# A change to a kernel

A Trainium2 kernel in raw Bass. Each change is traced through the code before it is run; then its result is given, and at the end why.

## The inputs

From the reference program:

~~~python
D_MODEL = 2048
BATCH = 1
SEQ = 256
DEPTH = 1
DEC_BATCH = 8
DEC_SEQ = 4
PAST_LEN = 1024
PAGE_SIZE = 128
MLSTM_HEADS = 8
MLSTM_DH = 128
MLSTM_W = MLSTM_HEADS * MLSTM_DH
MLSTM_CHUNK = 64
MOBA_HEADS = 8
MOBA_DH = 128
MOBA_W = MOBA_HEADS * MOBA_DH
MOBA_BLOCK = 256
MOBA_TOPK = 3
MOBA_QCHUNK = 32
N_MEM = 256
XATTN_HEADS = 4
XATTN_DH = 128
XATTN_W = XATTN_HEADS * XATTN_DH
D_FF = -(-8 * D_MODEL // (3 * 256)) * 256
NORM_EPS = 1e-6
IN_SPLITS = (MLSTM_W, MLSTM_W, MLSTM_W, MLSTM_W, 2 * MLSTM_HEADS, MOBA_W, MOBA_W, MOBA_W, D_MODEL, D_MODEL)
IN_WIDTH = sum(IN_SPLITS)
IN_OFFSETS = tuple(sum(IN_SPLITS[:i + 1]) for i in range(len(IN_SPLITS) - 1))
kernel_name = 'hybrid_mlstm_moba_xattn_decode_step'
~~~

The reference program's inputs, by name, type and shape:

~~~text
x_prompt: float32 [1, 256, 2048]
x_sample: float32 [8, 4, 2048]
cache_k: float32 [1, 80, 128, 8, 128]
cache_v: float32 [1, 80, 128, 8, 128]
cache_mem_k: float32 [1, 8, 256, 4, 128]
cache_mem_v: float32 [1, 8, 256, 4, 128]
state_C: float32 [1, 8, 8, 128, 128]
state_n: float32 [1, 8, 8, 128]
state_m: float32 [1, 8, 8]
page_table: int32 [8, 8]
mem_prompt: float32 [1, 256, 2048]
norm_mix: float32 [1, 2048]
w_in: float32 [1, 2048, 11280]
b_if: float32 [1, 16]
mh_gain: float32 [1, 1024]
w_proj_m: float32 [1, 1024, 2048]
w_proj_a: float32 [1, 1024, 2048]
w_out: float32 [1, 2048, 2048]
norm_xattn: float32 [1, 2048]
norm_mem: float32 [1, 2048]
w_xq: float32 [1, 2048, 512]
w_xk: float32 [1, 2048, 512]
w_xv: float32 [1, 2048, 512]
w_xo: float32 [1, 512, 2048]
norm_ffn: float32 [1, 2048]
w_ffn_gate: float32 [1, 2048, 5632]
w_ffn_up: float32 [1, 2048, 5632]
w_ffn_down: float32 [1, 5632, 2048]
norm_final: float32 [2048]
~~~

## The kernel

This version passes the check below. Parts that the changes do not touch are left out, as marked.

~~~python
import numpy as np
import concourse.bass as bass
from concourse import mybir
from contextlib import ExitStack
F32 = mybir.dt.float32
F32R = mybir.dt.float32r
I32 = mybir.dt.int32
ACT = mybir.ActivationFunctionType
ALU = mybir.AluOpType
AX = mybir.AxisListType.X
ds = bass.ds
P = 128
D = 2048
KT = D // P
TP, NB, TS = 256, 8, 4
NS = NB * TS
NT = TP + NS
H, DH = 8, 128
XH = 4
# ... lines 20 to 22 left out
MEM = 256
FH = FF // P // 2
FU = FH // 2
OWN = NS - TS
NEG = -1e30
EPS = 1e-6
SCALE = float(DH) ** -0.5
# ... lines 30 to 38 left out
def constants():
    at = np.arange(P)
# ... lines 41 to 70 left out
class Phase:
# ... lines 72 to 84 left out
    def slot(self, u):
        return self.slots[u]
# ... lines 87 to 94 left out
    def conv(self, i, c):
        return i * self.convs + (self.conv0 + c)
    def half(self, c):
        return (self.conv0 + c) % 2
    def bank(self, t):
        return (self.tile0 + t) % 2
    def evacs(self, i, t):
        return i * (self.tiles // 2) + (self.tile0 + t) // 2
def wait(eng, sem, value):
    if not (isinstance(value, int) and value <= 0):
        eng.wait_ge(sem, value)
# ... lines 106 to 111 left out
        self.eng, self.sem, self.base, self.k, self.i, self.per = eng, sem, 0, 0, 0, 0
# ... lines 113 to 120 left out
    def run(self, ins):
        ins.then_inc(self.sem, 1)
        self.k += 1
    def sync(self):
        self.eng.wait_ge(self.sem, self.i * self.per + (self.base + self.k))
def build(nc, a, o):
# ... lines 127 to 144 left out
    p_up, p_dn = [], []
# ... lines 146 to 149 left out
    with ctx:
        arena_at = (nc.sbuf_base + 31) // 32 * 32
        top = [arena_at]
        def at(name, shape, offset, dt=F32):
            return nc.alloc_sbuf_tensor_at(name, shape, dt, offset=offset)
        def put(name, shape, dt=F32):
            off = top[0]
            n = 4 * int(np.prod(shape[1:]))
            top[0] = off + (n + 31) // 32 * 32
            assert top[0] <= nc.sbuf_usable_end, (name, top[0])
            return at(name, shape, off, dt)
        def sem(name):
            return ctx.enter_context(nc.semaphore(name))
        raw = [put(f"raw{s}", [P, UNIT]) for s in range(SLOTS)]
# ... lines 164 to 170 stand in the diff
        gains = put("gains", [P, 88])
        bif = put("b_if", [16, 1])
        K = {}
        off = 0
        for name, w in CONST.items():
            K[name] = blob[:, off:off + w]
# ... lines 177 to 186 left out
        top[0] = free0
        first_scratch = norm_scratch(0, ("sq", "tmp", "ms", "r", "u"))
        top[0] = ha0
        htmp = put("m_htmp", [P, 2, NT])
        gT = at("m_gT", [16, NT], ha0)
        arow = at("m_arow", [H, 2, NT], ha0)
        gtok = put("m_gtok", [P, 3, 16])
        lf, btok, atok, m0tok, mt = [put(f"m_{n}", [P, 3, H]) for n in ("lf", "b", "a", "m0", "mt")]
        aT = put("m_aT", [H, NT])
# ... lines 196 to 213 left out
        top[0] = s0
# ... lines 215 to 224 left out
        top[0] = s0 + 4 * (2 * H * NS + H * P)
# ... lines 226 to 234 left out
        top[0] = s0
# ... lines 236 to 238 left out
        top[0] = s0
        memT = put("c_memT", [P, KT, MEM])
        behind = top[0]
        later_scratch = norm_scratch(1, ("sq", "tmp"))
        top[0] = free0
# ... lines 244 to 246 left out
        top[0] = s0
# ... lines 248 to 250 left out
        top[0] = free0
        xrow = at("c_rows", [P, 2, XH * DH], free0)
        xP, xPT = put("c_P", [P, XH, 2, MEM]), put("c_PT", [P, XH, 2 * MEM])
        octx = put("c_ctx", [P, XH, NT])
        ctxh, ctxl = put("c_ctx_hi", [P, XH, NT], F32R), put("c_ctx_lo", [P, XH, NT], F32R)
        xmx, xsm = put("c_max", [P, XH, 2]), put("c_sum", [P, XH, 2])
        smx, ssm = put("c_smax", [P, 2]), put("c_ssum", [P, 2])
        xKT = [put(f"c_KT{n}", [P, 4, P]) for n in range(2)]
        assert top[0] <= s0
        top[0] = behind
        xq = put("c_qT", [P, XH, NT])
        xDP, xPTs = put("c_Ps", [P, 2, MEM]), put("c_PTs", [P, 4, P])
        xqpad = put("c_qpad", [P, NB, XH * (NS + TS)])
        top[0] = free0
# ... lines 265 to 271 stand in the diff
        ML_DVE, MO_DVE = 38, 7
        sqb = X[:].rearrange("p h c -> p (h c)")[:, 0:768].rearrange("p (r h c) -> p r h c", r=3, h=2)
        def sems(prefix, names):
            return [sem(prefix + n) for n in names.split()]
        const_in, ones_set, params_in, outs = sems("", "const_in ones_set params_in small_outputs_stored")
        landed = [sem(f"raw_landed{s}") for s in range(SLOTS)]
        slot_read = [sem(f"slot_read{s}") for s in range(SLOTS)]
        hi_ready, gemm_done = sems("", "hi_ready gemm_done")
        evac_done = [sem(f"evac_done{b}") for b in range(2)]
        tp_done, tp_even, tp_odd, gains_t, gains_set = sems("", "tp_done tp_even_copied tp_odd_copied gains_transposed gains_set")
# ... lines 282 to 289 stand in the diff
            "w_ready qc_copied k_transposed k_copied glast_psum glast_exponents wend_ready sw_ready sw_transposed swt_copied "
            "tq_ready kw_ready vexp_ready numerators numerators_copied squares meansq rstd h_scaled "
            "h_transposed tmp_ready h_hi h_lo c_added cp_ready c_decayed c_in c_stored cp_stored v_transposed v_copied "
            "n_ready n_transposed n_out_ready")
        (a_s1, a_x, a_p, a_pn, a_ptr, a_ptc, a_pv, a_tmp, a_hi, a_lo, a_ktr, a_kc, a_vtr, a_vc, a_ks, a_vs, a_vcp) = sems(
            "a_", "scores x_ready p_ready p_scaled p_transposed pt_copied pv tmp_ready h_hi h_lo k_transposed k_copied "
            "v_transposed v_copied k_stored v_stored v_sample_copied")
        (d_tab, d_pg, d_q, d_tr, d_ss, d_kta, d_ktd, d_sc, d_sm, d_p, d_pn, d_ptr, d_ptc, d_pva, d_pvb, d_va, d_vb, d_ht, d_h,
         d_hi, d_lo) = sems("d_", "table_in pages_in q_ready k_transposed scores_done k_copied_even k_copied_odd scores_of_batch "
# ... lines 299 to 311 stand in the diff
            return raw[s][:].rearrange("p (k c) -> p k c", c=256)[:, :, j * P:(j + 1) * P]
        def like(half, src):
            k, c = src.shape[1:]
            return half[:].rearrange("p k c -> p (k c)")[:, 0:k * c].rearrange("p (k c) -> p k c", c=c)
        def tok3(bank):
            return bank[:, 0:384].rearrange("p (r c) -> p r c", c=P)
# ... lines 318 to 321 left out
        def _(sp):
            sp.dma_start(blob[:], a["blob"]).then_inc(const_in, 16)
            def load(ph, i, u, dst, src):
                s = ph.slot(u)
                hold(sp, slot_read[s], ph.reads(i, u))
                sp.dma_start(dst, src).then_inc(landed[s], 16)
# ... lines 328 to 403 left out
            for f in range(2):
                with sp.Fori(0, FH // 2) as i:
                    load(p_up[f], i, 0, full(p_up[f], 0), w_g[:, :, ds(i * 256 + f * FH * P, 256)])
                    load(p_up[f], i, 1, full(p_up[f], 1), w_u[:, :, ds(i * 256 + f * FH * P, 256)])
                with sp.Fori(0, 8) as i:
# ... lines 409 to 414 stand in the diff
            nc.gpsimd.memset(m0tok[:], 0.0).then_inc(m_zero, 1)
            for buf in (gtok, gm, wend, hs):
# ... lines 417 to 421 left out
            def load_c(i):
                for hh in range(2):
                    gp.dma_start(C0[:, hh, :, :], cs[:, ds(2 * i + hh, 1), :, :].rearrange("k h b v -> k (h b) v")).then_inc(m_c0in, 16)
# ... lines 425 to 441 left out
            gp.wait_ge(m_no, 2)
            gp.dma_start(o["m_prompt"].rearrange("l b h -> (l b) h"), mt[P - 1:P, 1, :]).then_inc(outs, 16)
            gp.dma_start(o["m_sample"].rearrange("l b h -> (l b) h"), mt[TS - 1:NS:TS, 2, :]).then_inc(outs, 16)
            gp.dma_start(o["n_sample"].rearrange("l b h d -> (l b h) d"), noutS[:]).then_inc(outs, 16)
            gp.dma_start(o["n_prompt"].rearrange("l b h d -> (l b h) d"), noutP[:]).then_inc(outs, 16)
            def store_kv(i, ready, stored, st, op, os_):
                hold(gp, ready, i + 1)
                for t in range(2):
                    gp.dma_start(op[0, 0, t * P:(t + 1) * P, ds(2 * i, 2), :], st[:, t, :, :]).then_inc(stored, 16)
                gp.dma_start(os_.rearrange("l b t h d -> (l b t) h d")[:, ds(2 * i, 2), :], st[0:NS, 2, :, :]).then_inc(stored, 16)
            with gp.Fori(0, 4) as i:
                store_kv(i, a_vc, a_vs, vst, o["v_prompt"], o["v_sample"])
                nc.gpsimd.tensor_copy(Vs[:, ds(2 * i, 2), :], vst[0:NS, 2, :, :]).then_inc(a_vcp, 1)
                store_kv(i, a_kc, a_ks, kst, o["k_prompt"], o["k_sample"])
            gp.wait_ge(c_kvc, 4)
# ... lines 457 to 470 stand in the diff
            gp.wait_ge(a_vs, 16 * 12)
            gp.wait_ge(outs, 64)
        @block.scalar
        def _(act):
            ac = Chain(act, ach)
            def hi(ph, i, u, c, src):
                act.wait_ge(landed[ph.slot(u)], ph.landed(i, u))
                wait(act, gemm_done, ph.conv(i, c - 1))
                nc.scalar.activation(like(wh[ph.half(c)], src), src, ACT.Copy).then_inc(hi_ready, 1)
            def norm(q, src, n):
                sq, _, nms, nr, nu = later_scratch if q else first_scratch
                for k in range(0, KT, 2):
                    wait(act, sq_used, KT * q + k - 3)
                    nc.scalar.activation(sq[:, k % 4, 0:n], src[:, k, :], ACT.Square).then_inc(sq_ready, 1)
                act.wait_ge(ms_ready, q + 1)
                nc.scalar.activation(nu[:, 0:n], nms[:, 0:n], ACT.Ln).then_inc(ln_ready, 1)
                act.wait_ge(ln_ready, q + 1)
                nc.scalar.activation(nr[:, 0:n], nu[:, 0:n], ACT.Exp, scale=-0.5).then_inc(r_ready, 1)
            def norm_hi(q, n, g_, dst):
                ntmp = (later_scratch if q else first_scratch)[1]
                act.wait_ge(nt_ready, 4 * q + g_ + 1)
                nc.scalar.activation(dst[:, 4 * g_:4 * g_ + 4, 0:n], ntmp[:, g_ % 2, :, 0:n], ACT.Copy).then_inc(nh_ready, 1)
            for n in (0, 2, 4, 6, 8):
                act.wait_ge(tp_done, n + 1)
                if n < 8:
                    t, k4 = n // 4, n % 4
                    nc.scalar.activation(xT[:, 4 * k4:4 * k4 + 4, t * P:(t + 1) * P],
                                         B[2 + n % 4][:].rearrange("p (k c) -> p k c", c=P), ACT.Copy).then_inc(tp_even, 1)
                else:
                    nc.scalar.activation(xT[:, :, TP:NT], B[2][:].rearrange("p (k c) -> p k c", c=NS), ACT.Copy).then_inc(tp_even, 1)
            act.wait_ge(tp_even, 5)
            act.wait_ge(tp_odd, 4)
            hi(p_gate, 0, 0, 0, gate_src)
            norm(0, xT, NT)
            for g_ in range(4):
                norm_hi(0, NT, g_, xh)
# ... lines 507 to 518 stand in the diff
                src = G[p_ml.bank(t)][:, 0:NT]
                if u == 3:
                    ins = nc.scalar.activation(mo[:, hh, :], src, ACT.Exp, scale=-1.0)
                else:
                    ins = nc.scalar.activation((mv, mq, mk)[u][:, hh, :], src, ACT.Copy, scale=SCALE if u == 2 else 1.0)
                ins.then_inc(evac_done[p_ml.bank(t)], 1)
            def ml_attn(p, j):
                if j == 0:
                    act.wait_ge(m_g, p + 1)
                    nc.scalar.activation(wprev[:], wprev[:], ACT.Exp).then_inc(m_em, 1)
                    nc.scalar.activation(emm[:], emm[:], ACT.Exp).then_inc(m_em, 1)
                    for hh in range(2):
                        nc.scalar.activation(X[:, hh, 0:P], X[:, hh, 0:P], ACT.Exp, bias=ng[:, 0, hh:hh + 1])
                        nc.scalar.activation(X[:, hh, P:384], X[:, hh, P:384], ACT.Exp, bias=ng[:, 1, hh:hh + 1])
                        nc.scalar.activation(X[0:32, hh, 384:416], X[0:32, hh, 384:416], ACT.Exp,
                                             bias=ng[0:32, 2, hh:hh + 1]).then_inc(m_w, 1)
# ... lines 535 to 584 left out
            def mo_evac(i, t):
# ... lines 586 to 588 left out
                scale = SCALE if u == 1 else 1.0
# ... lines 590 to 647 left out
            def a_copy(dst, src):
                return nc.scalar.activation(dst, src, ACT.Copy)
# ... lines 650 to 687 left out
            for n in (0, 2, 4, 6):
                act.wait_ge(tp_done, 9 + n + 1)
                t, k4 = n // 4, n % 4
# ... lines 691 to 712 left out
            for j in range(2, 8):
                mem_hi(j)
                mem_evac(j - 2)
                if j == 4:
                    act.wait_ge(evac_done[0], p_mem.evacs(0, (0 + p_mem.tile0) % 2))
                    act.wait_ge(evac_done[1], p_mem.evacs(0, (1 + p_mem.tile0) % 2))
# ... lines 719 to 726 left out
            for n in range(4):
                act.wait_ge(c_kvt, n + 1)
                a_copy((mVt, mKt)[n // 2][:, n % 2, :], B[2 + n][:]).then_inc(c_kvc, 1)
            for j in range(2, 6):
                if j < 4:
                    xq_hi(j)
# ... lines 733 to 754 stand in the diff
                hi(p_xo, 0, j // 2, j, xo_src(j))
            act.wait_ge(c_xo, 4)
            act.wait_ge(c_out, 64)
            hi(p_up[0], 0, 0, 0, src256(p_up[0].slot(0), 0))
            norm(3, xT, NT)
            for g_ in range(4):
                norm_hi(3, NT, g_, xh)
            def up_evac(f, i, t):
                ph = p_up[f]
                act.wait_ge(gemm_done, ph.conv(i, t + 1))
                a_copy(fg[:, t, :], G[ph.bank(t)][:, 0:NT])
                nc.scalar.activation(fe[:, t, :], G[ph.bank(t)][:, 0:NT], ACT.Exp, scale=-1.0).then_inc(evac_done[ph.bank(t)], 1)
            def up_hi(f, i):
                act.wait_ge(f_a, i * 2 + (2 + f * FH))
                a_copy(fah[:, ds(i * 2, 2), :], fa[:]).then_inc(f_hi, 1)
# ... lines 770 to 777 left out
            for f in range(2):
                up_body(f, 0, True)
                with act.Fori(1, FH // 2) as i:
                    up_body(f, i, False)
                def dn_hi(i, j):
                    hi(p_dn[f], i, j // 2, j, src256(p_dn[f].slot(j // 2), j % 2)[:, 0:FU])
                dn_hi(0, 0)
# ... lines 785 to 800 stand in the diff
            def lo(ph, i, u, c, src):
                dve.wait_ge(hi_ready, ph.conv(i, c + 1))
                nc.vector.tensor_tensor(like(wl[ph.half(c)], src), src, like(wh[ph.half(c)], src).bitcast(F32),
                                        ALU.subtract).then_inc(slot_read[ph.slot(u)], 1)
            def norm(q, src, n, lo_first=None):
                sq, _, nms, nr, nu = later_scratch if q else first_scratch
                for k in range(1, KT, 2):
                    wait(dve, sq_used, KT * q + k - 3)
                    nc.vector.tensor_tensor(sq[:, k % 4, 0:n], src[:, k, :], src[:, k, :], ALU.mult).then_inc(sq_odd, 1)
                if lo_first:
                    lo_first()
                dve.wait_ge(sq_used, KT * (q + 1))
                nc.vector.tensor_scalar(nms[:, 0:n], B[2][:, 0:n], 1.0 / D, EPS, ALU.mult, ALU.add).then_inc(ms_ready, 1)
                dve.wait_ge(r_ready, q + 1)
                dve.wait_ge(ms_ready, q + 1)
                dc.run(nc.vector.tensor_tensor(nu[:, 0:n], nr[:, 0:n], nr[:, 0:n], ALU.mult))
                dc.sync()
                dc.run(nc.vector.tensor_tensor(nu[:, 0:n], nu[:, 0:n], nms[:, 0:n], ALU.mult))
                dc.sync()
                dc.run(nc.vector.tensor_scalar(nu[:, 0:n], nu[:, 0:n], -0.5, 1.5, ALU.mult, ALU.add))
                dc.sync()
                dc.run(nc.vector.tensor_tensor(nr[:, 0:n], nr[:, 0:n], nu[:, 0:n], ALU.mult))
                dc.sync()
            def norm_x(q, src, gain, n, g_):
                _, ntmp, _, nr, _ = later_scratch if q else first_scratch
# ... lines 826 to 846 left out
            for n in (1, 3, 5, 7):
                dve.wait_ge(tp_done, n + 1)
                t, k4 = n // 4, n % 4
                nc.vector.tensor_copy(xT[:, 4 * k4:4 * k4 + 4, t * P:(t + 1) * P],
                                      B[2 + n % 4][:].rearrange("p (k c) -> p k c", c=P)).then_inc(tp_odd, 1)
            dve.wait_ge(gains_t, 1)
            nc.vector.tensor_copy(gains[:], B[6][:, 0:88]).then_inc(gains_set, 1)
            nc.vector.tensor_copy(n0T[:], B[7][:, 0:64]).then_inc(gains_set, 1)
            dve.wait_ge(gains_set, 2)
            dve.wait_ge(tp_even, 5)
# ... lines 857 to 880 stand in the diff
            nnv = nnew[:].rearrange("p (b h) -> p h b", h=H)
            def ml_arow(p):
                for hh in range(2):
                    nc.vector.tensor_scalar(arow[:, hh, :], aT[:], ident[0:H, ds(2 * p + hh, 1)], None, ALU.mult).then_inc(m_arow, 1)
            def vexp_of(hh):
                nc.vector.tensor_tensor(vexp[:], mV[0:32, 2, hh, 0:P].unsqueeze(1).broadcast_to([32, NB, P]),
                                        wsel[:, hh, :].unsqueeze(2).broadcast_to([32, NB, P]), ALU.mult).then_inc(m_vx, 1)
# ... lines 888 to 1149 left out
            def add_to_x(ph, i, t, conv, m):
                dve.wait_ge(gemm_done, ph.conv(i, conv + 1))
                nc.vector.tensor_tensor(xT[:, m, :], xT[:, m, :], G[ph.bank(t)][:, 0:NT].unsqueeze(1), ALU.add).then_inc(evac_done[ph.bank(t)], 1)
# ... lines 1153 to 1161 left out
            for n in (1, 3, 5, 7):
                dve.wait_ge(tp_done, 9 + n + 1)
                t, k4 = n // 4, n % 4
# ... lines 1165 to 1189 left out
            for j in range(2, 8):
                mem_lo(j)
                if j == 4:
                    for b in range(2):
                        dve.wait_ge(evac_done[b], p_mem.evacs(0, (b + p_mem.tile0) % 2))
                    norm(2, xT, NT)
                if j > 4:
                    norm_step(2, xT, 16, NT, j - 5, xh, xl)
            xq_lo(0)
            norm_step(2, xT, 16, NT, 3, xh, xl)
            for j in range(1, 4):
                xq_lo(j)
            for b in range(2):
# ... lines 1203 to 1209 stand in the diff
            nc.vector.tensor_copy(xqpad[:].rearrange("p b (h c) -> p b h c", c=NS + TS)[:, :, :, 0:TS],
# ... lines 1211 to 1232 stand in the diff
            for u in range(2):
                dve.wait_ge(c_spv, u + 1)
                nc.vector.tensor_copy(xrow[:, u, :], B[5 + u][:]).then_inc(c_st, 1)
            for u in range(2):
                dve.wait_ge(c_rows, u + 1)
                for h in range(XH):
                    last = nc.vector.tensor_copy(octx[:, h, TP + 16 * u:TP + 16 * u + 16].rearrange("p (b t) -> p b t", t=TS),
                                                 B[2 + u][:, h * P:(h + 1) * P].rearrange("p (b c) -> p b c", c=NS)[:, :, h * TS:(h + 1) * TS])
            last.then_inc(c_ctx, 1)
            dve.wait_ge(c_ctx, 3)
            dve.wait_ge(c_chi, 1)
            nc.vector.tensor_tensor(ctxl[:], octx[:], ctxh[:].bitcast(F32), ALU.subtract).then_inc(c_clo, 1)
            def xo_add(c):
                dve.wait_ge(gemm_done, p_xo.conv(0, c + 1))
# ... lines 1247 to 1285 left out
            for f in range(2):
# ... lines 1287 to 1293 left out
                lo(ph, 0, 0, 0, src256(ph.slot(0), 0)[:, 0:FU])
                up_mul(f, FH // 2 - 1, 1)
                up_lo(f, FH // 2 - 1)
                def dn_body(i, first):
                    for j in range(4):
                        if j or not first:
                            lo(ph, i, j // 2, j, src256(ph.slot(j // 2), j % 2)[:, 0:FU])
# ... lines 1301 to 1323 stand in the diff
            def tile(ph, i, u, c, t, n=NT, x_sem=None, x0=0, x=None):
                s, half, bank = ph.slot(u), ph.half(c), ph.bank(t)
                rh, rl = x or (xh, xl)
                pe.wait_ge(slot_read[s], ph.reads(i, u, c % 2 + 1))
                wait(pe, evac_done[bank], ph.evacs(i, t))
                for k in range(KT):
# ... lines 1330 to 1335 left out
                last.then_inc(gemm_done, 1)
            def norm(q, n):
                sq = (later_scratch if q else first_scratch)[0]
                for k in range(KT):
                    pe.wait_ge((sq_ready, sq_odd)[k % 2], KT // 2 * q + k // 2 + 1)
                    mm(B[2][:, 0:n], ones[:], sq[:, k % 4, 0:n], start=k == 0, stop=k == KT - 1).then_inc(sq_used, 1)
            def one(out, lhsT, rhs, start=True, stop=True):
                return mm(out, lhsT, rhs, start=start, stop=stop)
            def tr(out, src):
                n = src.shape[0]
                return nc.tensor.transpose(out, src, ident[0:n, 0:n])
            pe.wait_ge(const_in, 16)
            pe.wait_ge(ones_set, 1)
            for n in range(9):
                t, k4 = n // 4, n % 4
# ... lines 1351 to 1360 left out
                last.then_inc(tp_done, 1)
            pe.wait_ge(params_in, PARAMS)
            tr(B[6][:, 0:88], grow[:])
            tr(B[7][:, 0:64], n0raw[:]).then_inc(gains_t, 1)
            pe.drain().then_inc(slot_read[0], 1)
            pe.drain().then_inc(slot_read[1], 1)
            pe.wait_ge(tp_even, 5)
            norm(0, NT)
            tile(p_gate, 0, 0, 0, 0, x_sem=xn_ready)
            pe.wait_ge(evac_done[0], 1)
# ... lines 1371 to 1387 stand in the diff
                    tr(banks[hh][:, 0:P], src[:, hh, 0:P])
                    tr(banks[hh][:, P:2 * P], src[:, hh, P:TP])
                    last = tr(banks[hh][0:32, 2 * P:3 * P], src[:, hh, TP:NT])
                return last
            def ml_attn(p, j):
                if j == 0:
                    pe.wait_ge(evac_done[p_ml.bank(5)], p_ml.evacs(p, 5) + 1)
                    pe.wait_ge(evac_done[p_ml.bank(4)], p_ml.evacs(p, 4) + 1)
# ... lines 1396 to 1611 left out
            for n in range(8):
                t, k4 = n // 4, n % 4
# ... lines 1614 to 1628 left out
            for j in range(8):
                if j == 4:
                    pe.wait_ge(ms_ready, 2)
                    norm(2, NT)
                tile(p_mem, 0, j // 2, j, j, n=MEM, x_sem=None if j else xn_ready, x0=4, x=(mxh, mxl))
            for j in range(4):
                tile(p_xq, 0, j // 2, j, j, x_sem=None if j else xn_ready, x0=8)
                if j == 0:
                    for b in range(2):
                        pe.wait_ge(evac_done[b], p_xq.evacs(0, (b + p_xq.tile0) % 2))
                    for n in range(4):
                        for h in range(XH):
                            last = tr(B[2 + n][:, h * P:(h + 1) * P], (mvT, mkT)[n // 2][:, h, (n % 2) * P:(n % 2 + 1) * P])
                        last.then_inc(c_kvt, 1)
            pe.wait_ge(c_kvc, 4)
            for b in range(2):
                pe.wait_ge(evac_done[b], p_up[0].evacs(0, (b + p_up[0].tile0) % 2))
# ... lines 1646 to 1652 stand in the diff
            def xscore(n, m, kt):
                b, c = n // 2, n // 8 * MEM + (n % 2) * P
                return one(B[6][b % 4 * NS:b % 4 * NS + NS, c:c + P], xqpad[:, b, m * NS:(m + 1) * NS], kt, start=m == 0, stop=m == XH - 1)
# ... lines 1656 to 1681 stand in the diff
                pe.wait_ge(landed[s], p_xv.landed(0, u))
                for b in range(4):
                    for m in range(2):
                        c = (2 * b + m) * XH * DH
                        last = one(B[5 + u][b * NS:(b + 1) * NS, :], xPTs[:, 2 * u + m, b * NS:(b + 1) * NS], raw[s][:, c:c + XH * DH],
                                   start=m == 0, stop=m == 1)
                last.then_inc(slot_read[s], 1)
                pe.drain().then_inc(c_spv, 1)
            for u in range(2):
                pe.wait_ge(c_st, u + 1)
                for h in range(XH):
                    last = tr(B[2 + u][:, h * P:(h + 1) * P], xrow[:, u, h * P:(h + 1) * P])
                last.then_inc(c_rows, 1)
            pe.wait_ge(c_clo, 1)
            for c in range(4):
# ... lines 1697 to 1701 left out
                for m in range(4):
                    out = B[4 * (c % 2) + m][:, 0:NT]
                    for k in range(XH):
                        cols = slice(m * P, (m + 1) * P)
# ... lines 1706 to 1711 left out
            for f in range(2):
# ... lines 1713 to 1720 left out
                def dn_tile(i, j, first):
                    u, t, half = j // 2, j % 2, ph.half(j)
                    if first and j % 2 == 0:
                        pe.wait_ge(f_lo, f * (FH // 2) + (FU // 2 + 1, FH // 2)[u])
                    pe.wait_ge(slot_read[ph.slot(u)], ph.reads(i, u, t + 1))
                    if u == 0:
                        pe.wait_ge(evac_done[ph.bank(t)], ph.evacs(i, t))
                    out = G[ph.bank(t)][:, 0:NT]
                    for k in range(FU):
                        kk = u * FU + k
                        mm(out, wh[half][:, k, :], fah[:, kk, :], start=kk == 0, stop=False)
                        mm(out, wh[half][:, k, :], fal[:, kk, :], start=False, stop=False)
                        last = mm(out, wl[half][:, k, :], fah[:, kk, :], start=False, stop=kk == FH - 1)
# ... lines 1734 to 1753 stand in the diff
    mem_k_prompt=(1, 1, MEM, XH, DH), mem_v_prompt=(1, 1, MEM, XH, DH),
    k_sample=(1, NB, TS, H, DH), v_sample=(1, NB, TS, H, DH), C_sample=(1, NB, H, DH, DH),
    n_sample=(1, NB, H, DH), m_sample=(1, NB, H))
# ... lines 1757 to 1771 left out
~~~

## The check

Each version is built for the chip and then run in the instruction-level simulator with its race detector on. The run must end, and the outputs must be finite and agree with the reference within bounds. A version can fail by a data race, a semaphore race, a deadlock, NaN or inf, wrong values, a read of memory that it has not written, or a refusal by the build. The simulator fills memory that was never written with NaN and refuses most reads of bytes that still belong to an earlier tile.

## Change 1, to the kernel above

~~~diff
--- before.py
+++ after.py
@@ -164,7 +164,9 @@
         wh = [put(f"w_hi{s}", [P, KT, P], F32R) for s in range(2)]
         wl = [put(f"w_lo{s}", [P, KT, P], F32R) for s in range(2)]
         xT = put("xT", [P, KT, NT])
+        xn_at = top[0]
         xh, xl = put("xn_hi", [P, KT, NT], F32R), put("xn_lo", [P, KT, NT], F32R)
+        xn_end = top[0]
         blob = put("consts", [P, CW])
         ones = put("ones", [P, P])
         grow = put("gain_rows", [88, P])
@@ -265,7 +267,11 @@
         fah, fal = put("f_hi", [P, FH, NT], F32R), put("f_lo", [P, FH, NT], F32R)
         fg, fe, fa = [put(f"f_{n}", [P, 2, NT]) for n in ("g", "e", "a")]
         assert top[0] <= nc.sbuf_usable_end
-        yout = at("y_tok", [P, 3, D], arena_at)
+        top[0] = xn_at
+        yout, gbc = put("y_tok", [P, 3, D]), put("y_gain", [P, D])
+        ytile = put("y_tile", [P, 2, NT])
+        yss, yms, yr, yu = put("y_ss", [P, 3, 8]), put("y_ms", [P, 3]), put("y_r", [P, 3]), put("y_u", [P, 3])
+        assert top[0] <= xn_end
         B = [ctx.enter_context(nc.psum_tensor(f"bank{b}", [P, 512], F32)) for b in range(8)]
         G = B[0:2]
         PARAMS = 16 * 13
@@ -282,8 +288,8 @@
         sq_ready, sq_odd, sq_used, ms_ready, ln_ready, r_ready, nt_ready, nh_ready, xn_ready = sems(
             "norm_", "sq_even_ready sq_odd_ready sq_used ms_ready ln_ready r_ready tmp_ready hi_ready xn_ready")
         dch, ach, pch = sems("", "dve_order act_order pool_order")
-        g_t, g_tok, g_abs, g_lf, g_cum, g_a, g_aT, g_aTs = sems(
-            "gate_", "transposed tokens softplus lf cumsum a aT aT_copied")
+        g_step = sem("gate_step_done")
+        g_t, g_tok, g_abs, g_lf, g_cum, g_a, g_aT, g_aTs = range(1, 9)
         (m_mem, m_zero, m_arow, m_s1, m_g, m_em, m_w, m_qc, m_ktr, m_kc, m_gl, m_gls, m_we, m_sw, m_s2, m_swt, m_tq, m_kw,
          m_vx, m_s3, m_hs, m_sq, m_ms, m_sc, m_hsr, m_s4, m_tmp, m_hi, m_lo, m_cadd, m_cp, m_cdec, m_c0in, m_c0s,
          m_cps, m_vtr, m_vc, m_n, m_nt, m_no) = sems("m_", "buffers_set m0_zeroed arow scores g_ready em_ready "
@@ -299,13 +305,14 @@
             "exponents_ready p_ready p_scaled p_transposed pt_copied pv_first_heads pv_last_heads "
             "h_rows_first h_rows_last h_transposed h_ready h_hi h_lo")
         x_p, x_pe, x_uhi, x_ulo = sems("x_", "products products_read u_hi u_lo")
-        (c_kvt, c_kvc, c_out, c_s, c_x, c_p, c_pn, c_ptr, c_ptc, c_pv,
-         c_sc, c_st, c_rows, c_sx, c_sp, c_spn, c_spt, c_spc, c_spv, c_ctx, c_chi, c_clo, c_xo) = sems("c_",
-            "kv_transposed kv_copied kv_stored scores x_ready p_ready p_scaled p_transposed "
-            "pt_copied pv s_scores_done s_h_rows s_h_transposed s_x_ready "
-            "s_p_ready s_p_scaled s_p_transposed s_pt_copied s_pv ctx_ready ctx_hi ctx_lo xo_added")
+        (c_kvt, c_kvc, c_out, c_step, c_pv, c_sc, c_st, c_rows, c_sstep, c_spv, c_ctx, c_chi, c_clo, c_xo) = sems("c_",
+            "kv_transposed kv_copied kv_stored prompt_step_done pv s_scores_done s_h_rows s_h_transposed sample_step_done "
+            "s_pv ctx_ready ctx_hi ctx_lo xo_added")
+        c_s, c_x, c_p, c_pn, c_ptr, c_ptc = range(1, 7)
+        c_sx, c_sp, c_spn, c_spt, c_spc = range(1, 6)
         f_a, f_hi, f_lo = sems("f_", "a_ready hi lo")
-        y_r, y_out = sems("y_", "rows_ready stored")
+        y_gain, y_x, y_t, y_ev, y_sq, y_ms, y_ln, y_r, y_dve, y_act, y_out = sems("y_",
+            "gain_in tile_ready tile_transposed tile_copied tile_squared ms_ready ln_ready r_ready rows_by_dve rows_by_act stored")
         block = ctx.enter_context(nc.Block())
         w_in = a["w_in"].rearrange("l (t p) n -> p (l t) n", p=P)
         def src256(s, j):
@@ -409,6 +416,14 @@
                     for u in range(2):
                         k0 = f * FH + u * FU
                         load(p_dn[f], i, u, full(p_dn[f], u)[:, 0:FU], w_d[:, k0:k0 + FU, ds(i * 256, 256)])
+            yp = o["y_prompt"].rearrange("b (t p) d -> (b t) p d", p=P)
+            for t, q, ready, at_least in ((0, 0, y_dve, 1), (1, 0, y_act, 1), (0, 1, y_dve, 2), (1, 1, y_act, 2),
+                                                         (2, 0, y_dve, 3), (2, 1, y_dve, 4)):
+                cols = slice(q * (D // 2), (q + 1) * (D // 2))
+                sp.wait_ge(ready, at_least)
+                dst = yp[t] if t < 2 else o["y_sample"].rearrange("b t d -> (b t) d")
+                sp.dma_start(dst[:, cols], yout[0:(P, P, NS)[t], t, cols]).then_inc(y_out, 16)
+            sp.wait_ge(y_out, 96)
         @block.gpsimd
         def _(gp):
             nc.gpsimd.memset(ones[:], 1.0).then_inc(ones_set, 1)
@@ -457,14 +472,9 @@
             for st, name in ((mVt, "mem_v_prompt"), (mKt, "mem_k_prompt")):
                 for t in range(2):
                     gp.dma_start(o[name][0, 0, t * P:(t + 1) * P].rearrange("t h d -> t (h d)"), st[:, t, :]).then_inc(c_out, 16)
-            yp = o["y_prompt"].rearrange("b (t p) d -> (b t) p d", p=P)
-            for t in range(3):
-                gp.wait_ge(tp_even, 9 + 2 * t + 2)
-                gp.wait_ge(tp_odd, 8 + 2 * t + 2)
-                dst = yp[t] if t < 2 else o["y_sample"].rearrange("b t d -> (b t) d")
-                gp.dma_start(dst, yout[0:(P, P, NS)[t], t, :]).then_inc(y_out, 16)
+            gp.wait_ge(gemm_done, p_dn[1].conv(0, 0))
+            gp.dma_start(gbc[:], a["norm_final"].partition_broadcast(P)).then_inc(y_gain, 16)
             gp.wait_ge(c_out, 64)
-            gp.wait_ge(y_out, 48)
             gp.wait_ge(m_c0s, 128)
             gp.wait_ge(m_cps, 64)
             gp.wait_ge(a_ks, 16 * 12)
@@ -507,12 +517,12 @@
             act.wait_ge(params_in, PARAMS)
             act.wait_ge(gemm_done, 1)
             nc.scalar.activation(gT[:], G[0][0:16, 0:NT], ACT.Identity, bias=bif[:]).then_inc(evac_done[0], 1)
-            act.wait_ge(g_tok, 1)
+            act.wait_ge(g_step, g_tok)
             ac.run(nc.scalar.activation(lf[:], gtok[:, :, H:2 * H], ACT.Abs))
             ac.sync()
             ac.run(nc.scalar.activation(lf[:], lf[:], ACT.Exp, scale=-1.0))
             ac.sync()
-            nc.scalar.activation(lf[:], lf[:], ACT.Ln, bias=1.0).then_inc(g_abs, 1)
+            nc.scalar.activation(lf[:], lf[:], ACT.Ln, bias=1.0).then_inc(g_step, 1)
             def ml_evac(i, t):
                 u, hh = t // 2, t % 2
                 act.wait_ge(gemm_done, p_ml.conv(i, t + 1))
@@ -733,22 +743,22 @@
                 t = j - 2
                 act.wait_ge(gemm_done, p_xq.conv(0, t + 1))
                 nc.scalar.activation(xq[:, t, :], G[p_xq.bank(t)][:, 0:NT], ACT.Copy, scale=SCALE).then_inc(evac_done[p_xq.bank(t)], 1)
-            act.wait_ge(c_x, 1)
+            act.wait_ge(c_step, c_x)
             for h in range(XH):
                 for r in range(2):
                     last = nc.scalar.activation(xP[:, h, r, :], xP[:, h, r, :], ACT.Exp, bias=xmx[:, h, r:r + 1], accum_out=xsm[:, h, r:r + 1])
-            last.then_inc(c_p, 1)
+            last.then_inc(c_step, 1)
             k_copies(xKT, d_tr, d_ss, d_kta, 128, 0, 0, a_copy)
-            act.wait_ge(c_ptr, 1)
+            act.wait_ge(c_step, c_ptr)
             for h in range(XH):
                 last = a_copy(xPT[:, h, :], B[2 + h][:])
-            last.then_inc(c_ptc, 1)
-            act.wait_ge(c_sx, 1)
+            last.then_inc(c_step, 1)
+            act.wait_ge(c_sstep, c_sx)
             for u in range(2):
                 last = nc.scalar.activation(xDP[:, u, :], xDP[:, u, :], ACT.Exp, bias=smx[:, u:u + 1], accum_out=ssm[:, u:u + 1])
-            last.then_inc(c_sp, 1)
-            act.wait_ge(c_spt, 1)
-            a_copy(xPTs[:], B[2][:].rearrange("p (m c) -> p m c", c=P)).then_inc(c_spc, 1)
+            last.then_inc(c_sstep, 1)
+            act.wait_ge(c_sstep, c_spt)
+            a_copy(xPTs[:], B[2][:].rearrange("p (m c) -> p m c", c=P)).then_inc(c_sstep, 1)
             act.wait_ge(c_ctx, 3)
             a_copy(ctxh[:], octx[:]).then_inc(c_chi, 1)
             for j in range(4):
@@ -785,16 +795,36 @@
                 up_hi(f, FH // 2 - 1)
                 for j in range(1, 4):
                     dn_hi(0, j)
-                with act.Fori(1, 8) as i:
-                    for j in range(4):
-                        dn_hi(i, j)
-            act.wait_ge(evac_done[p_dn[1].bank(0)], p_dn[1].evacs(8, 0))
-            act.wait_ge(evac_done[p_dn[1].bank(1)], p_dn[1].evacs(8, 1))
-            norm(4, xT, NT)
-            for n in range(0, 12, 2):
-                act.wait_ge(tp_done, 17 + n + 1)
-                rows_ = (P, P, NS)[n // 4]
-                a_copy(yout[0:rows_, n // 4, (n % 4) * 512:(n % 4) * 512 + 512], B[2 + n % 4][0:rows_, :]).then_inc(tp_even, 1)
+                if f == 0:
+                    with act.Fori(1, 8) as i:
+                        for j in range(4):
+                            dn_hi(i, j)
+            def y_square(i):
+                act.wait_ge(y_t, i + 1)
+                wait(act, y_sq, i)
+                for t in range(3):
+                    rows_ = (P, P, NS)[t]
+                    last = nc.scalar.activation(B[5 + t][0:rows_, 0:256], B[2 + t][0:rows_, 0:256], ACT.Square,
+                                                accum_out=yss[0:rows_, t, ds(i, 1)])
+                last.then_inc(y_sq, 1)
+            for j in range(4):
+                dn_hi(1, j)
+            with act.Fori(2, 8) as i:
+                for j in range(4):
+                    dn_hi(i, j)
+                    if j == 0:
+                        y_square(i - 2)
+            y_square(6)
+            y_square(7)
+            act.wait_ge(y_ms, 1)
+            nc.scalar.activation(yu[:], yms[:], ACT.Ln).then_inc(y_ln, 1)
+            act.wait_ge(y_ln, 1)
+            nc.scalar.activation(yr[:], yu[:], ACT.Exp, scale=-0.5).then_inc(y_r, 1)
+            act.wait_ge(y_r, 2)
+            act.wait_ge(y_ev, 8)
+            for q in range(2):
+                cols = slice(q * (D // 2), (q + 1) * (D // 2))
+                nc.scalar.activation(yout[:, 1, cols], yout[:, 1, cols], ACT.Copy, scale=yr[:, 1:2]).then_inc(y_act, 1)
         @block.vector
         def _(dve):
             dc = Chain(dve, dch)
@@ -857,24 +887,24 @@
             dve.wait_ge(tp_odd, 4)
             norm(0, xT, NT, lambda: lo(p_gate, 0, 0, 0, gate_src))
             norm_apply(0, xT, 0, NT)
-            dve.wait_ge(g_t, 1)
+            dve.wait_ge(g_step, g_t)
             dve.wait_ge(m_mem, 1)
             dc.run(nc.vector.tensor_copy(gtok[:, 0:2, :], B[3][:, 0:32].rearrange("p (r c) -> p r c", c=16)))
-            nc.vector.tensor_copy(gtok[0:32, 2, :], B[3][0:32, 32:48]).then_inc(g_tok, 1)
-            dve.wait_ge(g_tok, 1)
-            dve.wait_ge(g_abs, 1)
+            nc.vector.tensor_copy(gtok[0:32, 2, :], B[3][0:32, 32:48]).then_inc(g_step, 1)
+            dve.wait_ge(g_step, g_tok)
+            dve.wait_ge(g_step, g_abs)
             dc.sync()
-            nc.vector.scalar_tensor_tensor(lf[:], gtok[:, :, H:2 * H], 0.0, lf[:], ALU.min, ALU.subtract).then_inc(g_lf, 1)
+            nc.vector.scalar_tensor_tensor(lf[:], gtok[:, :, H:2 * H], 0.0, lf[:], ALU.min, ALU.subtract).then_inc(g_step, 1)
             dc.run(nc.vector.memset(btok[:], 0.0))
             dc.sync()
-            dve.wait_ge(g_cum, 1)
+            dve.wait_ge(g_step, g_cum)
             dc.run(nc.vector.tensor_copy(btok[:, 0:2, :], B[4][:, 0:16].rearrange("p (r c) -> p r c", c=H)))
             dc.run(nc.vector.tensor_copy(btok[0:32, 2, :], B[4][0:32, 16:24]))
             dc.sync()
-            nc.vector.tensor_tensor(atok[:], gtok[:, :, 0:H], btok[:], ALU.subtract).then_inc(g_a, 1)
-            dve.wait_ge(g_aT, 1)
-            nc.vector.tensor_copy(aT[:], B[5][0:H, 0:NT]).then_inc(g_aTs, 1)
-            dve.wait_ge(g_aTs, 1)
+            nc.vector.tensor_tensor(atok[:], gtok[:, :, 0:H], btok[:], ALU.subtract).then_inc(g_step, 1)
+            dve.wait_ge(g_step, g_aT)
+            nc.vector.tensor_copy(aT[:], B[5][0:H, 0:NT]).then_inc(g_step, 1)
+            dve.wait_ge(g_step, g_aTs)
             dve.wait_ge(params_in, PARAMS)
             m0v = m0bc[:].rearrange("p (b h) -> p h b", h=H)
             n0v = n0T[:].rearrange("p (b h) -> p h b", h=H)
@@ -1203,7 +1233,7 @@
                 dve.wait_ge(evac_done[b], p_up[0].evacs(0, (b + p_up[0].tile0) % 2))
             dc.run(nc.vector.memset(xqpad[:], 0.0))
             dc.sync()
-            dve.wait_ge(c_s, 1)
+            dve.wait_ge(c_step, c_s)
             for h in range(XH):
                 dc.run(nc.vector.tensor_copy(xP[:, h, :, :], B[2 + h][:].rearrange("p (r c) -> p r c", c=MEM)))
             dc.sync()
@@ -1211,22 +1241,22 @@
                                   xq[:, :, TP:NT].rearrange("p h (b t) -> p b h t", t=TS)).then_inc(d_q, 1)
             dc.run(nc.vector.reduce_max(xmx[:], xP[:], AX))
             dc.sync()
-            nc.vector.tensor_scalar(xmx[:], xmx[:], -1.0, None, ALU.mult).then_inc(c_x, 1)
+            nc.vector.tensor_scalar(xmx[:], xmx[:], -1.0, None, ALU.mult).then_inc(c_step, 1)
             k_copies(xKT, d_tr, d_ss, d_ktd, 128, 0)
-            dve.wait_ge(c_p, 1)
+            dve.wait_ge(c_step, c_p)
             dc.run(nc.vector.reciprocal(xsm[:], xsm[:]))
             dc.sync()
-            nc.vector.tensor_tensor(xP[:], xP[:], xsm[:].unsqueeze(3).broadcast_to([P, XH, 2, MEM]), ALU.mult).then_inc(c_pn, 1)
+            nc.vector.tensor_tensor(xP[:], xP[:], xsm[:].unsqueeze(3).broadcast_to([P, XH, 2, MEM]), ALU.mult).then_inc(c_step, 1)
             dve.wait_ge(c_sc, 1)
             dc.run(nc.vector.tensor_copy(xDP[:], B[6][:].rearrange("p (u c) -> p u c", c=MEM)))
             dc.sync()
             dc.run(nc.vector.reduce_max(smx[:], xDP[:], AX))
             dc.sync()
-            nc.vector.tensor_scalar(smx[:], smx[:], -1.0, None, ALU.mult).then_inc(c_sx, 1)
-            dve.wait_ge(c_sp, 1)
+            nc.vector.tensor_scalar(smx[:], smx[:], -1.0, None, ALU.mult).then_inc(c_sstep, 1)
+            dve.wait_ge(c_sstep, c_sp)
             dc.run(nc.vector.reciprocal(ssm[:], ssm[:]))
             dc.sync()
-            nc.vector.tensor_tensor(xDP[:], xDP[:], ssm[:].unsqueeze(2).broadcast_to([P, 2, MEM]), ALU.mult).then_inc(c_spn, 1)
+            nc.vector.tensor_tensor(xDP[:], xDP[:], ssm[:].unsqueeze(2).broadcast_to([P, 2, MEM]), ALU.mult).then_inc(c_sstep, 1)
             for q in range(2):
                 dve.wait_ge(c_pv, q + 1)
                 nc.vector.tensor_copy(octx[:, 2 * q:2 * q + 2, 0:TP], B[6 + q][:].rearrange("p (h c) -> p h c", c=TP)).then_inc(c_ctx, 1)
@@ -1301,23 +1331,62 @@
                         if j < 2 and not first:
                             add_to_x(ph, i - 1, j, j + 2, ds(i * 2 + (j - 2), 1))
                 dn_body(0, True)
-                with dve.Fori(1, 8) as i:
-                    dn_body(i, False)
-                add_to_x(ph, 7, 0, 2, ds(14, 1))
                 if f == 0:
+                    with dve.Fori(1, 8) as i:
+                        dn_body(i, False)
+                    add_to_x(ph, 7, 0, 2, ds(14, 1))
                     lo(p_up[1], 0, 0, 0, src256(p_up[1].slot(0), 0))
-                add_to_x(ph, 7, 1, 3, ds(15, 1))
+                    add_to_x(ph, 7, 1, 3, ds(15, 1))
                 dve.wait_ge(f_lo, (f + 1) * (FH // 2))
-            dve.wait_ge(evac_done[p_dn[1].bank(0)], p_dn[1].evacs(8, 0))
-            dve.wait_ge(evac_done[p_dn[1].bank(1)], p_dn[1].evacs(8, 1))
-            norm(4, xT, NT)
-            nr = later_scratch[3]
-            for k in range(KT):
-                nc.vector.scalar_tensor_tensor(xT[:, k, :], xT[:, k, :], gains[:, 64 + k:65 + k], nr[:], ALU.mult, ALU.mult).then_inc(y_r, 1)
-            for n in range(1, 12, 2):
-                dve.wait_ge(tp_done, 17 + n + 1)
-                rows_ = (P, P, NS)[n // 4]
-                nc.vector.tensor_copy(yout[0:rows_, n // 4, (n % 4) * 512:(n % 4) * 512 + 512], B[2 + n % 4][0:rows_, :]).then_inc(tp_odd, 1)
+            def y_tile(i, j):
+                dve.wait_ge(gemm_done, ph.conv(i, j + 3))
+                wait(dve, y_t, i)
+                nc.vector.tensor_tensor(ytile[:, j:j + 1, :], xT[:, ds(i * 2 + j, 1), :], G[ph.bank(j + 2)][:, 0:NT].unsqueeze(1),
+                                        ALU.add).then_inc(y_x, 1)
+                nc.vector.engine_nop().then_inc(evac_done[ph.bank(j + 2)], 1)
+            def y_copy(i):
+                dve.wait_ge(y_t, i + 1)
+                for t in range(3):
+                    rows_ = (P, P, NS)[t]
+                    last = nc.vector.tensor_tensor(yout[0:rows_, t, ds(i * 256, 256)], B[2 + t][0:rows_, 0:256],
+                                                   gbc[0:rows_, ds(i * 256, 256)], ALU.mult)
+                last.then_inc(y_ev, 1)
+            def y_body(i, copy):
+                for j in range(4):
+                    lo(ph, i, j // 2, j, src256(ph.slot(j // 2), j % 2)[:, 0:FU])
+                    if j < 2:
+                        y_tile(i - 1, j)
+                if copy:
+                    y_copy(i - 2)
+            dve.wait_ge(gemm_done, ph.conv(0, 0))
+            nc.vector.memset(yss[:], 0.0)
+            y_body(1, False)
+            dve.wait_ge(y_gain, 16)
+            with dve.Fori(2, 8) as i:
+                y_body(i, True)
+            y_copy(6)
+            y_tile(7, 0)
+            y_tile(7, 1)
+            y_copy(7)
+            dve.wait_ge(y_sq, 8)
+            dc.run(nc.vector.reduce_sum(yms[:], yss[:], AX))
+            dc.sync()
+            nc.vector.tensor_scalar(yms[:], yms[:], 1.0 / D, EPS, ALU.mult, ALU.add).then_inc(y_ms, 1)
+            dve.wait_ge(y_r, 1)
+            dc.run(nc.vector.tensor_tensor(yu[:], yr[:], yr[:], ALU.mult))
+            dc.sync()
+            dc.run(nc.vector.tensor_tensor(yu[:], yu[:], yms[:], ALU.mult))
+            dc.sync()
+            dc.run(nc.vector.tensor_scalar(yu[:], yu[:], -0.5, 1.5, ALU.mult, ALU.add))
+            dc.sync()
+            nc.vector.tensor_tensor(yr[:], yr[:], yu[:], ALU.mult).then_inc(y_r, 1)
+            dve.wait_ge(y_r, 2)
+            dve.wait_ge(y_ev, 8)
+            for t in (0, 2):
+                for q in range(2):
+                    rows_, cols = (P, P, NS)[t], slice(q * (D // 2), (q + 1) * (D // 2))
+                    nc.vector.tensor_scalar(yout[0:rows_, t, cols], yout[0:rows_, t, cols], yr[0:rows_, t:t + 1], None,
+                                            ALU.mult).then_inc(y_dve, 1)
         @block.tensor
         def _(pe):
             mm = nc.tensor.matmul
@@ -1371,17 +1440,17 @@
             pe.wait_ge(m_mem, 1)
             tr(B[3][:, 0:16], gT[:, 0:P])
             tr(B[3][:, 16:32], gT[:, P:TP])
-            tr(B[3][0:32, 32:48], gT[:, TP:NT]).then_inc(g_t, 1)
-            pe.wait_ge(g_lf, 1)
+            tr(B[3][0:32, 32:48], gT[:, TP:NT]).then_inc(g_step, 1)
+            pe.wait_ge(g_step, g_lf)
             one(B[4][:, 0:8], K["tri"], lf[:, 0, :])
             one(B[4][:, 8:16], ones[:], lf[:, 0, :], stop=False)
             one(B[4][:, 8:16], K["tri"], lf[:, 1, :], start=False)
-            one(B[4][0:32, 16:24], K["tris"][0:32], lf[0:32, 2, :]).then_inc(g_cum, 1)
-            pe.wait_ge(g_a, 1)
+            one(B[4][0:32, 16:24], K["tris"][0:32], lf[0:32, 2, :]).then_inc(g_step, 1)
+            pe.wait_ge(g_step, g_a)
             tr(B[5][0:8, 0:P], atok[:, 0, :])
             tr(B[5][0:8, P:TP], atok[:, 1, :])
-            tr(B[5][0:8, TP:NT], atok[0:32, 2, :]).then_inc(g_aT, 1)
-            pe.wait_ge(g_aTs, 1)
+            tr(B[5][0:8, TP:NT], atok[0:32, 2, :]).then_inc(g_step, 1)
+            pe.wait_ge(g_step, g_aTs)
             n0v = n0T[:].rearrange("p (b h) -> p h b", h=H)
             def rows(banks, src, n):
                 for hh in range(2):
@@ -1646,7 +1715,7 @@
             for h in range(XH):
                 for r in range(2):
                     last = one(B[2 + h][:, r * MEM:(r + 1) * MEM], xq[:, h, r * P:(r + 1) * P], mkT[:, h, :])
-            last.then_inc(c_s, 1)
+            last.then_inc(c_step, 1)
             def xsrc(n, m):
                 c = (n % 8) * XH * DH + m * DH
                 return raw[p_xk.slot(n // 8)][:, c:c + DH]
@@ -1656,26 +1725,26 @@
             pe.wait_ge(d_q, NB + 1)
             k_scores(p_xk, 0, 0, xKT, 128, xsrc, xscore)
             pe.drain().then_inc(c_sc, 1)
-            pe.wait_ge(c_pn, 1)
+            pe.wait_ge(c_step, c_pn)
             for h in range(XH):
                 for m in range(2):
                     for r in range(2):
                         last = tr(B[2 + h][:, m * MEM + r * P:m * MEM + (r + 1) * P], xP[:, h, r, m * P:(m + 1) * P])
-            last.then_inc(c_ptr, 1)
-            pe.wait_ge(c_ptc, 1)
-            pe.wait_ge(c_sx, 1)
+            last.then_inc(c_step, 1)
+            pe.wait_ge(c_step, c_ptc)
+            pe.wait_ge(c_sstep, c_sx)
             for h in range(XH):
                 for m in range(2):
                     last = one(B[6 + h // 2][:, (h % 2) * TP:(h % 2 + 1) * TP], mVt[:, m, h * P:(h + 1) * P], xPT[:, h, m * MEM:(m + 1) * MEM],
                                start=m == 0, stop=m == 1)
                 if h % 2:
                     last.then_inc(c_pv, 1)
-            pe.wait_ge(c_spn, 1)
+            pe.wait_ge(c_sstep, c_spn)
             for u in range(2):
                 for m in range(2):
                     last = tr(B[2][:, (2 * u + m) * P:(2 * u + m + 1) * P], xDP[:, u, m * P:(m + 1) * P])
-            last.then_inc(c_spt, 1)
-            pe.wait_ge(c_spc, 1)
+            last.then_inc(c_sstep, 1)
+            pe.wait_ge(c_sstep, c_spc)
             pe.wait_ge(c_ctx, 2)
             for u in range(2):
                 s = p_xv.slot(u)
@@ -1734,20 +1803,28 @@
                     last.then_inc(gemm_done, 1)
                 for j in range(4):
                     dn_tile(0, j, True)
-                with pe.Fori(1, 8) as i:
-                    for j in range(4):
-                        dn_tile(i, j, False)
-            norm(4, NT)
-            for n in range(12):
-                t, k4 = n // 4, n % 4
-                if t == 0:
-                    pe.wait_ge(y_r, 4 * k4 + 4)
-                if n >= 4:
-                    pe.wait_ge((tp_even, tp_odd)[n % 2], (9, 8)[n % 2] + (n - 4) // 2 + 1)
-                for k in range(4):
-                    rows_ = (P, P, NS)[t]
-                    last = tr(B[2 + n % 4][0:rows_, k * P:(k + 1) * P], xT[:, 4 * k4 + k, t * P:t * P + rows_])
-                last.then_inc(tp_done, 1)
+                if f == 0:
+                    with pe.Fori(1, 8) as i:
+                        for j in range(4):
+                            dn_tile(i, j, False)
+            def y_transpose(i):
+                pe.wait_ge(y_x, 2 * i + 2)
+                wait(pe, y_ev, i)
+                wait(pe, y_sq, i)
+                for j in range(2):
+                    for t in range(3):
+                        rows_ = (P, P, NS)[t]
+                        last = tr(B[2 + t][0:rows_, j * P:(j + 1) * P], ytile[:, j, t * P:t * P + rows_])
+                last.then_inc(y_t, 1)
+            def y_body(i):
+                for j in range(4):
+                    dn_tile(i, j, False)
+                    if j == 2:
+                        y_transpose(i - 1)
+            y_body(1)
+            with pe.Fori(2, 8) as i:
+                y_body(i)
+            y_transpose(7)
 OUTS = dict(
     y_prompt=(1, TP, D), y_sample=(NB, TS, D), k_prompt=(1, 1, TP, H, DH), v_prompt=(1, 1, TP, H, DH),
     C_prompt=(1, 1, H, DH, DH), n_prompt=(1, 1, H, DH), m_prompt=(1, 1, H),
~~~

### Trace

1. The hunks, in order.
 - `xn_at`/`xn_end`: bracket `xh`, `xl`.
 - `yout` moves from `arena_at` onto `xn_at`, joined by `gbc`, `ytile`, `yss`, `yms`, `yr`, `yu`.
 - Eight gate semaphores become `g_step` at levels 1..8.
 - Six cross-attention semaphores become `c_step`, five become `c_sstep`; new `y_*` semaphores.
 - SP: six half-row output stores. Pool: loads `gbc`, drops the stores.
 - ACT, DVE, PE gates and cross-attention: renamed increments and waits.
 - ACT: `y_square`, final scaling. DVE: `y_tile`, `y_copy`, Newton step, scaling. PE: `y_transpose` into banks 2..4. Norm 4 and its 12 groups of transposes go.

2. `g_step`. PE's transpose makes it 1. DVE waits 1 and makes 2. ACT waits 2 and makes 3. DVE waits 2 and 3 and makes 4. PE waits 4 and makes 5, DVE waits 5 and makes 6, PE waits 6 and makes 7, DVE waits 7 and makes 8, and PE and DVE wait 8. Each increment follows a wait on the level below, so a level can be reached only by its own producer.

3. `c_step`: PE 1, DVE 2 (after `c_s`), ACT 3 (after `c_x`), DVE 4 (after `c_p`), PE 5 (after `c_pn`), ACT 6 (after `c_ptr`), PE waits 6. `c_sstep`: DVE 1, ACT 2, DVE 3, PE 4, ACT 5. PE's `wait_ge(c_sstep, c_sx)` may find 2 or 3 already; that only means the first step is past. Both are strict chains.

4. Space. `xh` and `xl` hold 2 x 16 x 288 x 4 = 36864 bytes. The new tiles: 24576 + 8192 + 2304 + 96 + 3 x 32 = 35264. It fits, and the assert holds.

5. Who last reads `xh`, `xl`? The up projection of f = 1; `dn_tile` reads `fah`, `fal`. Pool waits `gemm_done` at `p_dn[1].conv(0, 0)`, which counts every earlier tile, before loading `gbc`. DVE waits the same before `memset(yss)`. ACT and DVE writes of `xh`/`xl` preceded those tiles. Reuse closes on those waits. `y_copy(0)`, the first reader of `gbc`, follows `wait_ge(y_gain, 16)`.

6. `y_tile(i, j)` waits `conv(i, j + 3)`. Convs go (u0,t0), (u0,t1), (u1,t0), (u1,t1), so t0 is complete at count 3 and t1 at 4. `bank(j + 2)` equals `bank(j)`. The sum goes to `ytile`; `xT` needs no update since nothing reads it later. `engine_nop().then_inc(evac_done...)`: could it fire before the add has read G? The Trainium skill's VectorE page says ENGINE_NOP does reach the engine, unlike a sequencer NOP, and its PSUM page says the VectorE queue is strict FIFO, so the release stands behind the add in the engine's own queue.

7. First trips. DVE `y_body(1, False)`: lo(1,0), y_tile(0,0), lo(1,1), y_tile(0,1), lo(1,2), lo(1,3); `y_x` = 2. PE `y_body(1)`: tiles 0..2, then `y_transpose(0)` wants `y_x` 2; the zero waits are skipped; `y_t` = 1. ACT after hi(2,0) does `y_square(0)` on `y_t` 1. DVE at the end of body 2 does `y_copy(0)`.

8. A cycle? Middle trip i = 4: PE `y_transpose(3)` wants `y_x` 8, `y_ev` 3, `y_sq` 3. `y_x` 8 comes from y_tile(3,1) after lo(4,1). `y_ev` 3 comes from `y_copy(2)` after lo(4,3), which needs hi(4,3), which needs tiles (4,0), (4,1), both ahead of the transpose on PE. `y_sq` 3 is `y_square(2)`, after hi(4,0). `y_copy(2)` wants `y_t` 3, given in PE body 3. y_tile(3,*) also wants `y_t` 3. No cycle. At the end, `y_copy(6)` gives `y_ev` 7, y_tile(7,1) gives `y_x` 16, `y_square(6)` gives `y_sq` 7, and `y_transpose(7)` runs.

9. `ytile` reuse: y_tile(i) waits `y_t` >= i, after the reads of i - 1. Banks 2..4 are rewritten only after `y_ev` and `y_sq` reach i. Banks 5..7 take ACT's square output and no other engine uses them here; their earlier use in the xo step is separated through the GEMM chain.

10. Do ACT and DVE touch banks 2..4 together? Both `y_square(i)` and `y_copy(i)` wait `y_t` >= i + 1; `y_square(i)` also has `wait(act, y_sq, i)`, on ACT's own squares, and neither waits for the other. Inside the loop `y_copy(i-2)` stands behind lo(i,3), which waits hi(i,3), issued by ACT after `y_square(i-2)`; so those reads are ordered. In the tail no hi follows: for i = 6 and 7 both engines are released by `y_t` = 7 and 8 and both read bank 2 first.

11. The Trainium skill's PSUM page says ACT read with DVE read on one bank and quadrant raises `PSUM_COLLISION` on hardware, reads against reads included. The bytes themselves are not written in that window: PE's next write waits on both `y_ev` and `y_sq`. So there is no read-write or write-write race, but there is an unordered same-bank pair. Whether the race detector counts two reads as a bank conflict is not settled by the printed lines. This is an open risk.

12. Values. `ytile[:, j]` transposed gives tokens by features (2i + j) x 128 onward, matching column i x 256 of `yout` and `gbc`. Squares come from the ungained rows, and `accum_out` fills `yss[rows, t, i]`. Rows 32..127 of t = 2 stay 0 from the memset, so `yms` there is EPS and Ln is finite. The memset precedes ACT's writes through `y_x` and `y_t`.

13. Finish. `reduce_sum` waits `y_sq` 8. ACT Ln waits `y_ms`; Exp waits `y_ln`; DVE waits `y_r` 1 and syncs each Newton step; `y_r` 2 releases both scalings, which also wait `y_ev` 8. Operands: one PSUM tensor input per DVE instruction, ACT PSUM writes in fp32, and Pool touches only SBUF. All are legal.

14. Stores. `y_dve` counts 1, 2 for t = 0 and 3, 4 for t = 2; `y_act` counts 1, 2 for t = 1; SP's table matches. Six DMAs give 96, which SP waits. Pool's removed `y_out` 48 wait is replaced by that. The waits of `tp_even`/`tp_odd` past norm 3 went with their increments.

15. Weighing. Values, memory reuse, merged chains and progress close. The riskiest access is the tail's pair of reads of banks 2..4 by ACT and DVE. The bytes are protected by PE's `wait(pe, y_ev, i)` and `wait(pe, y_sq, i)`, yet a bank-conflict rule that counts two reads would stop it as B. The forecast is a pass, with that as the main doubt.

Verdict before the run: it passes the check (chance of passing: 62 in 100).

### Result

The version failed with a data race.

~~~text
PsumBankConflict: PSUM bank conflict (core 0): Activation READ(bank2) and the earlier DVE READ(bank2) both use PSUM bank 2, partitions 0-31, and nothing orders them: the earlier instruction is DVE instruction #1443 and engine Activation is only synchronized with DVE instructions through #1442.
Prior Instruction I-4156 : DVE TensorTensor wait:S[y_tile_transposed]>=7 out=[dt.float32@y_tok_186_set+1536:[[6144, 128], [1, 256]]] in=[dt.float32@bank2_set:[[512, 128], [1, 256]], dt.float32@y_gain_187_set+1536:[[2048, 128], [1, 256]]] op=AluOpType.mult 
Current Instruction I-2425 : ACT Activation wait:S[y_tile_squared]>=6 out=[dt.float32@bank5_set:[[512, 128], [1, 256]], dt.float32@y_ss_189_set+6:[[24, 128], [1, 1]]] in=[dt.float32@bank2_set:[[512, 128], [1, 256]], 0, 1, 0] func=ActivationFunctionType.Square 
~~~

## Trying a fix

Steps 10 and 11 found this fault. DVE #1443, waiting `y_tile_transposed` >= 7, is `y_copy(6)`; the Activation Square, waiting `y_tile_squared` >= 6, is `y_square(6)`; both read bank 2. Trip 7 has the same pair. `y_copy` must wait for its trip's square; the reverse wait would deadlock the loop.

~~~diff
--- before.py
+++ after.py
@@ -1347,4 +1347,5 @@
             def y_copy(i):
                 dve.wait_ge(y_t, i + 1)
+                dve.wait_ge(y_sq, i + 1)
                 for t in range(3):
                     rows_ = (P, P, NS)[t]
~~~

`y_sq` reaches i + 1 only after all three squares of trip i, so banks 2 to 4 pass from ACT to DVE. PE's wait on `y_ev` then holds back the next transposes. In the loop, `y_square(i - 2)` stands after hi(i, 0), needing no copy of its trip; in the tail it needs only `y_t`. No cycle or new count arises. The remaining risk is a fault in the finish or stores that this stop hid. Chance of passing: 88 in 100.

The patched version passed the check.

The pass confirms that the detector now finds ACT and DVE ordered on banks 2 to 4 in every trip; the patched version was not run on a chip. The patch cures the fault, giving up any overlap of trip 6's or 7's squares and copies. "`y_copy` must wait" is too strong: `y_ev` waits before `y_square(6)` and `y_square(7)` alone would serve. "it needs only `y_t`" omits `wait(act, y_sq, i)`.

## Why change 1 failed

The rule comes from the message and from the Trainium skill's PSUM page: two engines on one bank and the same 32-partition quadrant need an order, reads included. Before the change each bank of the output transposes had one reading engine: ACT copied the even `B[2 + n % 4]`, DVE the odd. That page measures `PSUM_COLLISION`, status 1004 and mostly wrong data for overlapping ScalarE and VectorE reads. This kernel on a chip: not run.

The trace in hindsight. Step 10 found the exact pair: "both engines are released by `y_t` = 7 and 8 and both read bank 2 first". Step 11 holds: it cited the page's "reads against reads included", called the pair unordered and marked it an open risk, with "Whether the race detector counts two reads as a bank conflict is not settled". The page counts any two of the three engines on one bank and quadrant, and the run reported the unordered pair as a data race.

The false step is step 15, which forecast a pass and relied on `wait(pe, y_ev, i)` and `wait(pe, y_sq, i)`. Those hold back PE's next write and order nothing between ACT's and DVE's reads of the same trip.

The recounts in steps 4, 8 and 14 (35264 bytes, the i = 4 waits, 96) hold, and the patched version showed no second fault behind the first.

To carry over. When a change lets two engines use one bank and quadrant of PSUM, even if both only read, look for an order between those two engines on every trip, above all in the tail after a loop whose other traffic had ordered them. A shared producer's semaphore, or a writer that waits for both readers, does not by itself order the readers.
